# A change to a kernel

A Trainium2 kernel in Tile for eight cores. Each change is traced through the code before it is run; then its result is given, and at the end why.

## The inputs

From the reference program:

~~~python
D_MODEL = 1024
BATCH = 1
SEQ = 512
DEPTH = 1
MIX_WIDTH = D_MODEL
SSM_WIDTH = MIX_WIDTH // 2
ATTN_WIDTH = MIX_WIDTH - SSM_WIDTH
SSM_GROUP = 16
SSM_GROUPS = SSM_WIDTH // SSM_GROUP
SSM_STATE = 64
HEAD_DIM = 64
N_HEADS = ATTN_WIDTH // HEAD_DIM
IDX_HEADS = 8
IDX_DIM = 64
TOPK_MAX = 256
QBLOCK = 32
NUM_BUCKETS = 32
MAX_DISTANCE = 128
EPS = 1e-6
DT_MIN = 1e-3
DT_MAX = 1e-1
SPLITS = (SSM_WIDTH, SSM_WIDTH, ATTN_WIDTH, ATTN_WIDTH, ATTN_WIDTH, ATTN_WIDTH,
          IDX_HEADS * IDX_DIM, IDX_DIM, IDX_HEADS)
IN_WIDTH = 2 * SSM_WIDTH + 4 * ATTN_WIDTH + IDX_HEADS * IDX_DIM + IDX_DIM + IDX_HEADS
kernel_name = "hybrid_s5_dsa_parallel_heads"
~~~

The reference program's inputs, by name, type and shape, before any split over the cores:

~~~text
x: bfloat16 [1, 512, 1024]
c: bfloat16 [1, 1024]
rel_bias: bfloat16 [32, 8]
norm_g: bfloat16 [1, 1024]
w_ada: bfloat16 [1, 1024, 3072]
b_ada: bfloat16 [1, 3072]
w_in: bfloat16 [1, 1024, 3656]
q_gain: bfloat16 [1, 64]
k_gain: bfloat16 [1, 64]
a_re: bfloat16 [1, 32, 64]
a_im: bfloat16 [1, 32, 64]
log_dt: bfloat16 [1, 32]
b_re: bfloat16 [1, 32, 64, 16]
b_im: bfloat16 [1, 32, 64, 16]
c_re: bfloat16 [1, 32, 16, 64]
c_im: bfloat16 [1, 32, 16, 64]
d_skip: bfloat16 [1, 512]
w_glu: bfloat16 [1, 512, 512]
b_glu: bfloat16 [1, 512]
w_out: bfloat16 [1, 1024, 1024]
~~~

## The kernel

This version passes the check below. Parts that the changes do not touch are left out, as marked.

~~~python
import math
import ml_dtypes
import numpy as np
from concourse import bass, mybir
F32 = mybir.dt.float32
BF = mybir.dt.bfloat16
A = mybir.ActivationFunctionType
O = mybir.AluOpType
X = mybir.AxisListType.X
MESH = ("core_a", "core_b", "hbm")
GROUPS = [list(range(8))]
NEG = -1e30
MAGIC = 12582912.0
def input_shard_spec():
    return {
        "w_ada": (None, None, MESH),
        "b_ada": (None, MESH),
        "a_re": (None, MESH, None),
        "a_im": (None, MESH, None),
        "log_dt": (None, MESH),
        "b_re": (None, MESH, None, None),
        "b_im": (None, MESH, None, None),
# ... lines 23 to 48 left out
def kernel(tc, ins, outs):
# ... lines 50 to 60 left out
    with (
# ... lines 62 to 67 left out
        tc.tile_pool(name="dr", bufs=1, space=bass.MemoryType.DRAM) as dr,
        tc.manual_schedule(),
    ):
        def T(shape, dt, name):
            return sb.tile(shape, dt, name=name)
        def P(shape, dt, name):
            return pp.tile(shape, dt, name=name, tag="p")
        wz = T([128, 512], BF, "wz")
        v.memset(wz[:], 0.0)
        zt = pz.tile([128, 512], F32, name="zt")
        warm = zt[0:64, 384:512]
        def keep_warm(n, cols=128):
            for _ in range(n):
                t.matmul(warm[:, 0:cols], wz[:, 0:64], wz[:, 0:cols], start=True, stop=True)
# ... lines 82 to 87 left out
        vall = T([128, 8, 256], BF, "vall")
# ... lines 89 to 97 left out
        OH = T([33, 1024], BF, "OH")
        idf = T([128, 128], F32, "idf")
# ... lines 100 to 107 left out
        wR = T([128, 8, 256], BF, "wR")
        wr = w_in.rearrange("(k p) n -> p k n", p=128)
        def wcol(base):
            return wr[:, :, bass.ds(pid * 64 + base, 64)]
        are = T([128, 2], BF, "are")
# ... lines 113 to 118 left out
        dsk = T([128, 2], BF, "dsk")
        rb = T([33, 8], BF, "rb")
        gn = T([128, 1], BF, "gn")
# ... lines 122 to 128 left out
        slots = list(cc.sems)
        def bcast(pairs, kind, waits):
            r = slots.pop(0)
            n = 0
            for o_, i_ in pairs:
                if kind == "ag":
                    n += cc.remote_dma_broadcast_einops(o_, i_, remote_sem=r, repeat="R p f -> S p R f")
                else:
                    n += cc.remote_dma_broadcast_einops(o_, i_, remote_sem=r, rearrange="R p S f -> S p R f")
            cc.wait_inc(r, n, acquire=waits)
        def sl(ap):
            return ap.rearrange("p (S f) -> p S f", S=8)
# ... lines 141 to 167 left out
        one1 = T([1, 1], F32, "one1")
# ... lines 169 to 176 left out
        CL = T([128, 2, 2, 8, 32], BF, "CL")
# ... lines 178 to 210 left out
        NA = 9 + 128
        cyc = T([128, 2, 2, NA], F32, "cyc")
        cyr = T([128, 2, 2, NA], F32, "cyr")
        xT = T([128, 8, 512], BF, "xT")
        pts = [pl.tile([128, 4, 256], BF, name="pt", tag=f"L{kk}") for kk in range(4)]
        def xpose(i):
            for k in range(8):
                t.transpose(pts[i // 2 * 2 + k // 4][:, k % 4, 128 * (i % 2) : 128 * (i % 2) + 128], xs[:, i, 128 * k : 128 * k + 128], idb)
# ... lines 219 to 261 left out
        for j in range(4):
            sp.dma_start(out=dsk[32 * j : 32 * j + 32, :], in_=dkr)
        sp.dma_start(out=bgl[:], in_=ins["b_glu"][0].rearrange("(q p) -> p q", p=128))
        v.tensor_tensor(li[:], aim[:], dtt[:], O.mult)
        v.tensor_scalar(fr[:], li[:], 1.0 / (2 * math.pi), None, O.mult)
        v.tensor_scalar(ft[:], fr[:], MAGIC, MAGIC, O.add, O.subtract)
        v.tensor_tensor(fr[:], fr[:], ft[:], O.subtract)
        v.tensor_scalar(fr4[:], fr[:], 4.0, None, O.mult)
        v.tensor_scalar(ft4[:], fr4[:], MAGIC, MAGIC, O.add, O.subtract)
        v.tensor_tensor(fr4[:], fr4[:], ft4[:], O.subtract)
        def xt_evac(kk, half):
            c = slice(256 * half, 256 * half + 256)
            (s.copy if kk else v.tensor_copy)(xT[:, 4 * kk : 4 * kk + 4, c], pts[2 * half + kk][:])
        xpose(0)
        xoT = T([128, 8, 2, 64], BF, "xoT")
# ... lines 277 to 279 left out
        xpose(1)
        mv = T([128, 24], F32, "mv")
        s8 = T([128, 8], F32, "s8")
        shl = T([128, 8, 2], BF, "shl")
        msq = T([128, 8, 2], BF, "msq")
        v.tensor_copy(msq[:, :, 0], mall[:, :, 3])
        v.tensor_copy(mv[:].rearrange("p (r j) -> p r j", r=8), mall[:, :, 0:3])
        v.tensor_tensor(msq[:, :, 1], mall[:, :, 3], msq[:, :, 0], O.subtract)
        v.scalar_tensor_tensor(s8[:], mv[:, 8:16], 1.0, gb[:, 0:8], O.add, O.mult)
        v.tensor_copy(shl[:, :, 0], mv[:, 0:8])
        v.tensor_tensor(shl[:, :, 1], mv[:, 0:8], shl[:, :, 0], O.subtract)
        pms = P([128, 512], F32, "pms")
        for r in range(8):
            for hl in range(2):
                t.matmul(pms[:, 64 * r : 64 * r + 64], msq[:, r, hl : hl + 1].to_broadcast([128, 128]), id2b[:], start=hl == 0, stop=hl == 1)
        xt_evac(0, 0)
        v.tensor_tensor(lr[:], are[:], dtt[:], O.mult)
        for q in range(2):
            v.tensor_scalar(mag[:, q, :], jv, lr[:, q : q + 1], None, O.mult)
            v.tensor_scalar(cyc[:, q, 0, 0:9], jv, fr[:, q : q + 1], None, O.mult)
            v.tensor_scalar(cyc[:, q, 0, 9:NA], iom, fr4[:, q : q + 1], None, O.mult)
        xpose(2)
        keep_warm(10)
        lnm = T([128, 512], F32, "lnm")
        s.activation(lnm[:], pms[:], A.Ln, scale=1.0 / 1024, bias=epsc[:])
        ivr = T([2, 512], F32, "ivr")
        s.activation(ivr[:], lnm[0:2, :], A.Exp, scale=0.5)
        xt_evac(1, 0)
        ivh = T([2, 512], BF, "ivh")
        s.copy(ivh[:], ivr[:])
        rsb = T([128, 512], F32, "rsb")
        s.activation(rsb[:], lnm[:], A.Exp, scale=-0.5)
        ivl = T([2, 512], BF, "ivl")
        iv2 = T([1, 512], F32, "iv2")
        s.activation(mag[:], mag[:], A.Exp)
        tri = T([128, 2, 2, NA], F32, "tri")
        ftab = dr.tile([8, 1024], BF, name="ftab")
        fsb = T([8, 1024], BF, "fsb")
        bst = T([128, 4, 512], BF, "bst")
        def window(row, nrows):
            base = ftab[row : row + 1, bass.ds(448 - pid * 64, 512)]
            return bass.AP(base.tensor, base.offset, [[1, 64], [2048, nrows], [1, 512]], runtime_checks=base.runtime_checks,
                           dep_tracking_offset=ftab[row : row + 1, 0:512].offset)
        wAh = T([128, 8, 136], BF, "wAh")
        wAl = T([128, 8, 136], BF, "wAl")
        wBh = T([128, 8, 128], BF, "wBh")
        wBl = T([128, 8, 128], BF, "wBl")
        wRs = T([128, 8, 256], BF, "wRs")
        def lo_part(w, hi, lo, k):
            v.scalar_tensor_tensor(lo[:, k, :], w[:, k, :], s8[:, k : k + 1], hi[:, k, :], O.mult, O.subtract)
        def brow_mm(w, n):
            pb = P([2, n], F32, "pb")
            for k in range(8):
                t.matmul(pb[:], shl[:, k, :], w[:, k, :], start=k == 0, stop=k == 7)
            return pb
        def brow_split(pb, n, name):
            bh = T([2, n], BF, name + "h")
            bl = T([2, n], BF, name + "l")
            v.tensor_copy(bh[:], pb[:])
            v.tensor_tensor(bl[:], pb[:], bh[:], O.subtract)
            return bh, bl
        def proj(ps, hi, lo, k):
            t.matmul(ps, hi[:, k, 0:128], xT[:, k, :], start=k == 0, stop=False)
            t.matmul(ps, lo[:, k, 0:128], xT[:, k, :], start=False, stop=False)
        def hi_pool(w, hi, k):
            g.tensor_scalar(hi[:, k, :], w[:, k, :], s8[:, k : k + 1], 1.0, O.mult, O.mult)
        pbA = brow_mm(wA, 136)
        for k in range(8):
            hi_pool(wA, wAh, k)
        psA2 = [pl.tile([128, 512], F32, name="psA", tag=f"L{half}") for half in range(2)]
        psA = [p_[:, 0:256] for p_ in psA2]
        def projA(k, half):
            for w in (wAh, wAl):
                t.matmul(psA[half], w[:, k, 0:128], xT[:, k, 256 * half : 256 * half + 256], start=k == 0 and w is wAh, stop=False)
        pbB = None
        for k in range(8):
            lo_part(wA, wAh, wAl, k)
# ... lines 357 to 361 left out
        xt_evac(1, 1)
        s.preload_act_table_set("silu_and_others")
        v.tensor_scalar(cyc[:, :, 1, :], cyc[:, :, 0, :], 0.25, None, O.add)
        v.tensor_scalar(cyr[:], cyc[:], MAGIC, MAGIC, O.add, O.subtract)
        v.tensor_tensor(cyc[:], cyc[:], cyr[:], O.subtract)
        for k in range(4):
            hi_pool(wB, wBh, k)
        g.tensor_tensor(ivl[:], ivr[:], ivh[:], O.subtract)
        for k in range(4, 8):
            hi_pool(wB, wBh, k)
        s.activation(tri[:], cyc[:], A.Sin, scale=6.283185)
        for h in range(2):
            s.copy(xoT[:, 4 * h : 4 * h + 4, :, :],
                   pxo[:, :, 64 * h : 64 * h + 64].rearrange("p i (o q) -> p i o q", o=1).to_broadcast([128, 4, 2, 64]))
        bAh, bAl = brow_split(pbA, 136, "bA")
        pbB = brow_mm(wB, 128)
        for k in range(8):
            projA(k, 1)
        for half in range(2):
            c = slice(256 * half, 256 * half + 256)
            t.matmul(psA[half], bAh[:, 0:128], ivh[:, c], start=False, stop=False)
            t.matmul(psA[half], bAl[:, 0:128], ivh[:, c], start=False, stop=False)
            t.matmul(psA[half], bAh[:, 0:128], ivl[:, c], start=False, stop=True)
        qih = T([64, 512], BF, "qih")
        qil = T([64, 512], BF, "qil")
        kis = T([128, 512], BF, "kis")
        kih = T([128, 512], BF, "kih")
        lo_part(wB, wBh, wBl, 0)
        lo_part(wB, wBh, wBl, 1)
        lo_part(wB, wBh, wBl, 2)
        lo_part(wB, wBh, wBl, 3)
        ivo = T([2, 2, 2, 64], BF, "ivo")
        for d in range(2):
            v.tensor_copy(ivo[:, 0, d, :], ivh[:, bass.ds(pidv * 64, 64)])
            v.tensor_copy(ivo[:, 1, d, :], ivl[:, bass.ds(pidv * 64, 64)])
        for half in range(2):
            c = slice(256 * half, 256 * half + 256)
            s.copy(qih[:, c], psA[half][0:64, :])
            v.tensor_tensor(qil[:, c], psA[half][0:64, :], qih[:, c], O.subtract)
        bcast([(ist[0:64], sl(qih[:])), (ist[64:128], sl(qih[:])), (ilo[0:64], sl(qil[:])), (ilo[64:128], sl(qil[:]))], "a2a", [ist[:], ilo[:]])
        for half in range(2):
            c = slice(256 * half, 256 * half + 256)
            s.copy(kih[64:128, c], psA[half][64:128, :])
            v.tensor_tensor(kis[64:128, c], psA[half][64:128, :], kih[64:128, c], O.subtract)
        for half in range(2):
            c = slice(256 * half, 256 * half + 256)
            s.copy(kis[0:64, c], psA[half][64:128, :])
        for k in range(4, 8):
            lo_part(wB, wBh, wBl, k)
        v.tensor_copy(wg[64:128, 0, 0:2], kis[64:128, 0:2])
        s.preload_act_table_set("natural_log_exp_and_others")
        rsP = T([128, 128], F32, "rsP")
        rsH = T([128, 256], F32, "rsH")
        lam = T([128, 2, 2, 9], F32, "lam")
        for i in range(2):
            g.tensor_tensor(lam[:, :, i, :], mag[:], tri[:, :, i, 0:9], O.mult)
        for h in range(2):
            g.tensor_copy(rsH[64 * h : 64 * h + 64, :], rsb[64 * h : 64 * h + 64, 256 * h : 256 * h + 256])
        for k in range(8):
            hi_pool(wR, wRs, k)
        psB = pl.tile([128, 512], F32, name="psB", tag="L3")
        pwq = P([128, 8], F32, "pwq")
        ivo_h = ivo[:, 0].rearrange("p o q -> p (o q)")
        ivo_l = ivo[:, 1].rearrange("p o q -> p (o q)")
        wq = T([128, 4], F32, "wq")
        dw = T([128, 4, 64], F32, "dw")
        for k in range(8):
            for hl in (wAh, wAl):
                t.matmul(pwq[:], xoT[:, k].rearrange("p o q -> p (o q)"), hl[:, k, 128:136], start=k == 0 and hl is wAh, stop=False)
        t.matmul(pwq[:], ivo_h, bAh[:, 128:136], start=False, stop=False)
        t.matmul(pwq[:], ivo_h, bAl[:, 128:136], start=False, stop=False)
        t.matmul(pwq[:], ivo_l, bAh[:, 128:136], start=False, stop=True)
        for k in range(4):
            proj(psB[:], wBh, wBl, k)
        bBh, bBl = brow_split(pbB, 128, "bB")
        v.tensor_copy(wq[0:64, :], pwq[0:64, 0::2])
        v.tensor_copy(wq[64:128, :], pwq[64:128, 1::2])
        for hp in range(4):
            v.tensor_scalar(dw[:, hp, :], id2[:], wq[:, hp : hp + 1], None, O.mult)
        lmn = T([128, 2, 9], F32, "lmn")
        nr = T([128, 2], F32, "nr")
        kre = T([128, 2], F32, "kre")
        kim = T([128, 2], F32, "kim")
        v.tensor_tensor(tm[:], are[:], are[:], O.mult)
        v.tensor_tensor(tm2[:], aim[:], aim[:], O.mult)
        v.tensor_tensor(den[:], tm[:], tm2[:], O.add)
        v.reciprocal(den[:], den[:])
        v.tensor_scalar(lmn[:], lam[:, :, 1, :], -1.0, None, O.mult)
        v.tensor_scalar(nr[:], lam[:, :, 1, 1], 1.0, None, O.subtract)
        v.tensor_tensor(tm[:], lam[:, :, 0, 1], aim[:], O.mult)
        v.tensor_tensor(kim[:], lam[:, :, 0, 1], are[:], O.mult)
        v.tensor_tensor(kre[:], nr[:], are[:], O.mult)
        v.tensor_tensor(tm2[:], nr[:], aim[:], O.mult)
        v.tensor_tensor(kre[:], kre[:], tm[:], O.add)
        v.tensor_tensor(kim[:], kim[:], tm2[:], O.subtract)
        v.tensor_tensor(kre[:], kre[:], den[:], O.mult)
        v.tensor_tensor(kim[:], kim[:], den[:], O.mult)
        def b3(ap, n):
            return ap.rearrange("p (q o) -> p q o", o=1).to_broadcast([128, 2, n])
        Bre = T([128, 2, 16], F32, "Bre")
        Bim = T([128, 2, 16], F32, "Bim")
# ... lines 463 to 467 left out
        g.tensor_tensor(t17[:], bre[:], b3(kim[:], 16), O.mult)
        g.tensor_tensor(Bre[:], Bre[:], t16[:], O.subtract)
        g.tensor_tensor(Bim[:], Bim[:], t17[:], O.add)
        def cb5(ap, n):
            return ap.rearrange("p (o c) -> p o c", o=1).to_broadcast([128, n, 16])
        def lb(src, lo_, n):
            return src[:, lo_ : lo_ + n].rearrange("p (j o) -> p j o", o=1).to_broadcast([128, n, 16])
        def powers(e, q, dst, j0, nj, blk0, x_re, x_im):
            for part in range(2):
                ta = sb.tile([128, 5, 16], F32, name="ta", tag=f"ta{e is g}", bufs=2)
                tb = sb.tile([128, 5, 16], F32, name="tb", tag=f"tb{e is g}", bufs=2)
                a1, a2 = (x_re, x_im) if part == 0 else (x_im, x_re)
                neg = part == 1 and dst is CL
                e.tensor_tensor(ta[:, 0:nj, :], lb(lmn[:, q] if neg else lam[:, q, 1], j0, nj), cb5(a1, nj), O.mult)
                e.tensor_tensor(tb[:, 0:nj, :], lb(lam[:, q, 0], j0, nj), cb5(a2, nj), O.mult)
                op = O.add if (part == 1 and dst is Gd) else O.subtract
                for h2 in range(2):
                    r_ = slice(64 * h2, 64 * h2 + 64)
# ... lines 486 to 490 left out
        for h in range(2):
            t.matmul(psS[64 * h : 64 * h + 64, :], J2[0:64, 0:64], cst[:, 256 * h : 256 * h + 256], start=True, stop=False)
        rls = []
        def diag(hp, last=False):
            for h in range(2):
                t.matmul(psS[64 * h : 64 * h + 64, :], dw[:, hp, :], rls[hp][:, 256 * h : 256 * h + 256], start=False, stop=last)
        for hp in range(4):
            pr = pl.tile([128, 512], F32, name="pr", tag=f"L{(2, 0, 1, 2)[hp]}")
            for lo in range(2):
                for h2 in range(2):
                    h = 2 * hp + h2
                    o_ = pr[64 * h2 : 64 * h2 + 64, :]
                    if lo == 0:
                        t.matmul(o_, ist[:, h, :], kis[:], start=True, stop=False)
                    else:
                        t.matmul(o_, ilo[:, h, :], kis[:], start=False, stop=True)
            rl = sb.tile([128, 512], F32, name="rl", tag="rl", bufs=4)
            rls.append(rl)
            if hp % 2 == 0:
                s.activation(rl[:], pr[:], A.Relu)
            else:
                v.tensor_scalar(rl[:], pr[:], 0.0, None, O.max)
            if hp >= 1:
                diag(hp - 1)
            if hp < 3:
                proj(psB[:], wBh, wBl, 4 + hp)
        diag(3, True)
        proj(psB[:], wBh, wBl, 7)
        t.matmul(psB[:], bBh[:], ivh[:], start=False, stop=False)
        t.matmul(psB[:], bBl[:], ivh[:], start=False, stop=False)
        t.matmul(psB[:], bBh[:], ivl[:], start=False, stop=True)
        sqB = T([128, 512], F32, "sqB")
        s.activation(sqB[:], psB[:], A.Square)
        s.activation(iv2[:], ivr[0:1, :], A.Square)
        pct = P([128, 2, 32], BF, "pct")
        t.transpose(pct[:, 0, :], crl[:], idb[0:32, 0:32])
        t.transpose(pct[:, 1, :], cil[:], idb[0:32, 0:32])
        Ct = T([128, 2, 2, 16], F32, "Ct")
        pbR = brow_mm(wR, 256)
        bRh = T([2, 256], BF, "bRh")
        sco = T([128, 256], F32, "sco")
        scw = T([128, 256], F32, "scw")
        v.tensor_tensor(sco[:], psS, rsH[:], O.mult)
        hlB = T([128, 2, 512], BF, "hlB")
        inv = T([128, 512], F32, "inv")
        qn = T([128, 512], F32, "qn")
        gsc = T([128, 1], F32, "gsc")
        vloc = T([128, 4, 64], BF, "vloc")
        WT = T([128, 2, 2, 128], BF, "WT")
        t1C = T([128, 512], F32, "t1C")
        thC = T([128, 512], F32, "thC")
        siC = T([128, 512], BF, "siC")
        Xs = T([128, 2, 2, 128], F32, "Xs")
        G_ = T([128, 2, 2, 128], F32, "G_")
        xc = T([128, 2, 2, 128], F32, "xc")
        xsn = T([128, 2, 2, 128], F32, "xsn")
        Xp = T([128, 2, 2, 128], F32, "Xp")
        yc = T([128, 2, 2, 128], F32, "yc")
        ysn = T([128, 2, 2, 128], F32, "ysn")
        Tm = T([128, 2, 128], BF, "Tm")
        dskf = T([128, 2], F32, "dskf")
        gbc = T([128, 512], F32, "gbc")
        ps = {}
        pLs = []
        fills = {}
        gaps = []
        def trig(q, i):
            return tri[:, q, i, 9:NA].rearrange("p (o m) -> p o m", o=1).to_broadcast([128, 2, 128])
        def at(r):
            def deco(f):
                fills.setdefault(r, []).append(f)
                return f
            return deco
        ps["q"] = P([128, 512], F32, "pq")
        t.matmul(ps["q"][:], c64[:], iv2[:], start=True, stop=False)
        t.matmul(ps["q"][:], blk1[:], sqB[:], start=False, stop=True)
        s.copy(bRh[:], pbR[:])
        s.copy(Ct[:].rearrange("p r q c -> p r (q c)"), pct[:])
        for j in range(4):
            s.copy(rsP[32 * j : 32 * j + 32, :], rsb[32 * j : 32 * j + 32, j::4])
        s.activation(inv[:], ps["q"][:], A.Ln, scale=1.0 / 64)
        s.activation(inv[:], inv[:], A.Exp, scale=-0.5)
        s.preload_act_table_set("gelu_apprx_tanh_and_others")
        rsc = T([128, 4], F32, "rsc")
        prc = P([128, 4], F32, "prc")
        for i in range(4):
            t.matmul(prc[:, i : i + 1], rsb[0:1, 128 * i : 128 * i + 128], one1[:], start=True, stop=True)
        s.copy(rsc[:], prc[:])
        for n in range(2):
            pf = P([8, 512], F32, "pf")
            t.matmul(pf[:], rb[:], OH[:, 512 * n : 512 * n + 512], start=True, stop=True)
            s.copy(fsb[:, 512 * n : 512 * n + 512], pf[:])
        sp.dma_start(out=wg[:], in_=ins["w_glu"][0].rearrange("(q p) n -> p q n", p=128))
        wor = ins["w_out"][0].rearrange("(k p) n -> p k n", p=128)
        sp.dma_start(out=wo[:, 0:2, :], in_=wor[:, 0:2, :])
        sp.dma_start(out=ftab[0:8, :], in_=fsb[:])
        sp.dma_start(out=wo[:, 2:4, :], in_=wor[:, 2:4, :])
        for h2 in range(2):
            sp.dma_start(out=bst[64 * h2 : 64 * h2 + 64, :, :], in_=window(h2, 4))
        for i in range(2, 4):
            sp.dma_start(out=wo[:, 2 * i : 2 * i + 2, :], in_=wor[:, 2 * i : 2 * i + 2, :])
        U = T([128, 2, 128], BF, "U")
        psU = P([128, 2, 128], F32, "psU")
        for q in range(2):
            c0 = 192 + 32 * q
            for k in range(9):
                for j in range(4):
                    o_ = psU[32 * j : 32 * j + 32, q, :]
                    if k < 8:
                        t.matmul(o_, wRs[:, k, c0 : c0 + 32], xT[:, k, j::4], start=k == 0, stop=False, tile_position=(0, 32 * j))
                    else:
                        t.matmul(o_, bRh[:, c0 : c0 + 32], ivh[:, j::4], start=False, stop=True, tile_position=(0, 32 * j))
        v.tensor_scalar(gsc[0:64, :], gn[0:64, :], 0.125, None, O.mult)
        v.tensor_copy(gsc[64:128, :], gn[64:128, :])
        psV = P([128, 4, 64], F32, "psV")
        for i in range(4):
            for k in range(8):
                t.matmul(psV[:, i, :], xT[:, k, 128 * i : 128 * i + 128], wRs[:, k, 0:64], start=k == 0, stop=False)
            t.matmul(psV[:, i, :], ivh[:, 128 * i : 128 * i + 128], bRh[:, 0:64], start=False, stop=True)
        for i in range(4):
            s.activation(vloc[:, i, :], psV[:, i, :], A.Copy, scale=rsc[:, i : i + 1])
        pwt = P([128, 2, 2, 128], BF, "pwt")
        for q in range(2):
            for r in range(2):
                t.transpose(pwt[:, q, r, :], Gd[:, q, r].rearrange("p j c -> p (j c)"), idb)
        s.copy(WT[:], pwt[:])
        def piece(e):
            def deco(f):
                gaps.append((e, f))
                return f
            return deco
        def chunks(e, n, w, f, after=None):
            for i in range(n):
                @piece(e)
                def _(i=i):
                    f(slice(w * i, w * i + w))
                    if i == n - 1 and after:
                        after()
        for q in range(2):
            for part in range(2):
                ca = T([128, 5, 16], F32, f"ca{q}{part}")
                cb_ = T([128, 5, 16], F32, f"cb{q}{part}")
                @piece(4)
                def _(q=q, part=part, ca=ca, cb_=cb_):
                    a1, a2 = (Ct[:, 0, q, :], Ct[:, 1, q, :]) if part == 0 else (Ct[:, 1, q, :], Ct[:, 0, q, :])
                    v.tensor_tensor(ca[:], lb(lmn[:, q] if part else lam[:, q, 1], 0, 5), cb5(a1, 5), O.mult)
                    v.tensor_tensor(cb_[:], lb(lam[:, q, 0], 0, 5), cb5(a2, 5), O.mult)
                @piece(4)
                def _(q=q, part=part, ca=ca, cb_=cb_):
                    for h2 in range(2):
                        r_ = slice(64 * h2, 64 * h2 + 64)
                        v.tensor_tensor(CL[r_, q, part, 3:8, 16 * h2 : 16 * h2 + 16], ca[r_], cb_[r_], O.subtract)
        def after_u():
            ps["X"] = P([128, 2, 2, 128], F32, "pX")
            for q in range(2):
                for r in range(2):
                    t.matmul(ps["X"][:, q, r, :], WT[:, q, r, :], U[:, q, :], start=True, stop=True)
            s.copy(Xs[:], ps["X"][:])
            psC = P([128, 512], F32, "psC")
            ps["C"] = psC
            for k in range(8):
                t.matmul(psC[:], wRs[:, k, 64:192], xT[:, k, :], start=k == 0, stop=False)
            t.matmul(psC[:], bRh[:, 64:192], ivh[:], start=False, stop=True)
            ps["gt"] = P([128, 512], F32, "pgt")
            for k in range(8):
                h, i = k // 4, k % 4
                t.matmul(ps["gt"][64 * h : 64 * h + 64, 128 * i : 128 * i + 128], mv[:, 16 + k : 17 + k].to_broadcast([128, 64]), idf[:], start=True, stop=True)
            pT = P([128, 2, 128], F32, "pT")
            ps["T"] = pT
            for q in range(2):
                for r in range(2):
                    for j in range(4):
                        t.matmul(pT[32 * j : 32 * j + 32, q, :], Gd[:, q, r, 3, :],
                                 CL[:, q, r, 3 - j : 7 - j, :].rearrange("p j c -> p (j c)"),
                                 start=r == 0, stop=r == 1, tile_position=(0, 32 * j))
        @piece(8)
        def _():
            v.tensor_tensor(U[:], psU[:], rsP[:].rearrange("p (o m) -> p o m", o=1).to_broadcast([128, 2, 128]), O.mult)
            after_u()
        def after_qn():
            s.copy(hlB[:, 0, :], qn[:])
            g.tensor_tensor(hlB[:, 1, :], qn[:], hlB[:, 0, :], O.subtract)
            bcast([(qst[0:64], sl(hlB[0:64, 0, :])), (qst[64:128], sl(hlB[0:64, 0, :])), (qlo[:], sl(hlB[0:64, 1, :]))],
                  "a2a", [qst[:], qlo[:]])
            bcast([(kst[0:64], hlB[64:128, 0, :]), (kst[64:128], hlB[64:128, 1, :])], "ag", [kst[:]])
            bcast([(vall[:], vloc[:].rearrange("p i d -> p (i d)"))], "ag", [vall[:]])
            for q in range(2):
                g.tensor_tensor(xc[:, q], Xs[:, q], trig(q, 1), O.mult)
                g.tensor_tensor(xsn[:, q], Xs[:, q], trig(q, 0), O.mult)
                g.tensor_tensor(Xp[:, q, 0], xc[:, q, 0], xsn[:, q, 1], O.add)
                g.tensor_tensor(Xp[:, q, 1], xc[:, q, 1], xsn[:, q, 0], O.subtract)
        chunks(9, 4, 128, lambda c: v.scalar_tensor_tensor(qn[:, c], psB[:, c], gsc[:], inv[:, c], O.mult, O.mult), after_qn)
        for q in range(2):
            @piece(13)
            def _(q=q):
                if q == 0:
                    v.tensor_copy(dskf[:], dsk[:])
                v.scalar_tensor_tensor(Tm[:, q, :], idf[:], dskf[:, q : q + 1], ps["T"][:, q, :], O.mult, O.add)
        def after_t1():
            s.activation(thC[:], t1C[:], A.Tanh, scale=0.5)
            s.copy(gbc[:], ps["gt"][:])
        chunks(15, 4, 128, lambda c: v.tensor_tensor(t1C[:, c], ps["C"][:, c], rsb[:, c], O.mult), after_t1)
        def scan(e, q, r):
            @piece(e)
            def _():
                v.tensor_tensor_scan(G_[:, q, r, :], mag[:, q, 4:5].to_broadcast([128, 128]), Xp[:, q, r, :], 0.0, O.mult, O.add)
                if r == 1:
                    g.tensor_tensor(yc[:, q], G_[:, q], trig(q, 1), O.mult)
                    g.tensor_tensor(ysn[:, q], G_[:, q], trig(q, 0), O.mult)
                    g.tensor_tensor(Sp[:, q, 0, 1:128], yc[:, q, 0, 0:127], ysn[:, q, 1, 0:127], O.subtract)
                    g.tensor_tensor(Sp[:, q, 1, 1:128], yc[:, q, 1, 0:127], ysn[:, q, 0, 0:127], O.add)
        for r in range(2):
            scan(20, 0, r)
        def after_si():
            bcast([(szb[0:64, 1:9], sl(siC[0:64, :])), (szb[64:128, 0:8], sl(siC[0:64, :])),
                   (sab[0:64, 1:9], sl(siC[64:128, :])), (sab[64:128, 0:8], sl(siC[64:128, :]))],
                  "a2a", [szb[:], sab[:]])
        chunks(21, 4, 128, lambda c: v.scalar_tensor_tensor(siC[:, c], thC[:, c], 1.0, t1C[:, c], O.add, O.mult), after_si)
        for r in range(2):
            scan(26, 1, r)
        @at(10)
        def _():
            for hp in range(4):
                pL = pl.tile([128, 512], F32, name="pL", tag=f"L{hp}")
                pLs.append(pL)
                for lo in range(2):
                    for h2 in range(2):
                        h = 2 * hp + h2
                        o_ = pL[64 * h2 : 64 * h2 + 64, :]
                        if lo == 0:
                            t.matmul(o_, qst[:, h, :], kst[:, h, :], start=True, stop=False)
                        else:
                            t.matmul(o_, qlo[:, h, :], kst[0:64, h, :], start=False, stop=False)
                t.matmul(pL[:], J2, bst[:, hp, :], start=False, stop=False)
        yT = T([128, 8, 64], BF, "yT")
# ... lines 726 to 732 left out
        def ssm_out():
            pY = P([64, 512], F32, "pY")
            pYv = pY[:].rearrange("c (m j) -> c j m", j=4)
            for j in range(4):
                for r in range(3):
                    for q in range(2):
                        o_ = pYv[32 * q : 32 * q + 32, j, :]
                        if r == 0:
                            t.matmul(o_, Tm[:, q, 32 * j : 32 * j + 32], U[:, q, :], start=True, stop=False, tile_position=(0, 32 * q))
                        else:
                            t.matmul(o_, CL[:, q, r - 1, 4 + j, :], Sp[:, q, r - 1, :], start=False, stop=r == 2, tile_position=(0, 32 * q))
            s.activation(zT[:], pY[:], A.Gelu_apprx_tanh)
            bcast([(zb[0:64, 1:9], sl(zT[:])), (zb[64:128, 0:8], sl(zT[:]))], "a2a", [zb[:]])
            g.tensor_scalar(bgh[:], bgl[:], 0.5, 1.0, O.mult, O.mult)
            s.preload_act_table_set("exp_and_others")
        srt = T([128, 128], F32, "srt")
        e2f = T([64, 2, 64], F32, "e2f")
        v.tensor_copy(e2f[:], idf[0:64, 0:64].rearrange("p (o q) -> p o q", o=1).to_broadcast([64, 2, 64]))
        cur = sco
        def gap(n, every=False):
            while gaps and gaps[0][0] <= n or gaps and every:
                e = gaps.pop(0)
                e[1]()
                if not every and not (gaps and gaps[0][0] == e[0] == 4 and len(gaps) % 2):
                    break
        for r in range(16):
            m8 = srt[:, 8 * r : 8 * r + 8]
            v.max(out=m8, in_=cur[:])
            gap(2 * r)
            if r < 15:
                v.match_replace(scw[:], m8, cur[:], -3e38)
                cur = scw
                gap(2 * r + 1)
            for f in fills.get(r, ()):
                f()
            if r == 14:
                ssm_out()
            if 12 <= r < 15:
                t.matmul(warm[:, 0:8], onf[:, 0:64], m8, start=True, stop=True)
                keep_warm(10)
        gap(0, True)
        psh = P([64, 128], F32, "psh")
        t.matmul(psh[:], idf[64:128, 64:128], srt[64:128, :], start=True, stop=True)
        keep_warm(6)
        mrg = T([64, 129], F32, "mrg")
# ... lines 778 to 782 left out
        pth = P([128, 1], F32, "pth")
        t.matmul(pth[:], e2f[:].rearrange("p o q -> p (o q)"), thr[:], start=True, stop=True)
        keep_warm(6)
        thr2 = T([128, 1], F32, "thr2")
# ... lines 787 to 789 left out
        for hp in range(4):
# ... lines 791 to 796 left out
        PT = T([128, 4, 4, 128], BF, "PT")
        pya = zt[:, 0:256].rearrange("p (a b) -> p a b", a=4)
        def att_max(hp):
            v.tensor_reduce(nm[:, hp : hp + 1], pLs[hp][:], X, O.max, negate=True)
            s.activation(pe[:, hp, :], pLs[hp][:], A.Exp, bias=nm[:, hp : hp + 1], accum_out=sm[:, hp : hp + 1])
        def att_t(hp):
            v.reciprocal(rd[:, hp : hp + 1], sm[:, hp : hp + 1])
            v.tensor_scalar(pe[:, hp, :], pe[:, hp, :], rd[:, hp : hp + 1], None, O.mult)
            pPT = P([128, 4, 128], BF, "pPT")
            for kt in range(4):
                t.transpose(pPT[:, kt, :], pe[:, hp, 128 * kt : 128 * kt + 128], idb)
            keep_warm(4)
            if hp % 2 == 0:
                s.copy(PT[:, hp], pPT[:])
            else:
                v.tensor_copy(PT[:, hp], pPT[:])
        def att_v(hp):
            for kt in range(4):
                for h2 in range(2):
                    h = 2 * hp + h2
                    t.matmul(pya[64 * h2 : 64 * h2 + 64, hp, :], vall[:, h, 64 * kt : 64 * kt + 64],
                             PT[:, hp, kt, 64 * h2 : 64 * h2 + 64], start=kt == 0, stop=kt == 3)
        att_max(0)
# ... lines 820 to 834 left out
        for c in range(4):
            s.activation(thG[:, c, :], pG[:, c, :], A.Tanh, scale=0.5, bias=bgh[:, c : c + 1])
        v.scalar_tensor_tensor(zg[:], thG[:], 1.0, zv, O.add, O.mult)
        v.scalar_tensor_tensor(yT[:, 0:4, :], zg[:], 0.25, szv, O.mult, O.mult)
        v.scalar_tensor_tensor(yT[:, 4:8, :], pya[:], 0.5, sav, O.mult, O.mult)
# ... lines 840 to 842 left out
        for n in range(2):
            po = pl.tile([128, 256], F32, name="po", tag=f"L{n}")
            for k in range(8):
                for h in range(2):
                    c0 = 512 * h + 256 * n
                    t.matmul(po[64 * h : 64 * h + 64, :], yT[:, k, :], wo[:, k, c0 : c0 + 256], start=k == 0, stop=k == 7)
            v.tensor_tensor(of[:, 256 * n : 256 * n + 256], po[:], gbc[:, 256 * n : 256 * n + 256], O.mult)
            v.tensor_tensor(ob[:, n, :], of[:, 256 * n : 256 * n + 256], xo[:, 256 * n : 256 * n + 256], O.add)
            bcast([(oall[:, n], ob[:, n, :])], "ag", [oall[:, n]])
            for h in range(2):
                (sp if h == 0 else s).dma_start(out=orr[h, n], in_=oall[64 * h : 64 * h + 64, n])
        cc_cm.__exit__(None, None, None)
~~~

## The check

Each version is built for the chip and then run in the instruction-level simulator with its race detector on. The run must end, and the outputs must be finite and agree with the reference within bounds. A version can fail by a data race, a semaphore race, a deadlock, NaN or inf, wrong values, a read of memory that it has not written, or a refusal by the build. The simulator fills memory that was never written with NaN and refuses most reads of bytes that still belong to an earlier tile. Tile gives a tile its slot at its first write; tiles of one tag take their slots in the order in which the code first writes them, while other ready work may be reordered; a deadlock over slots is found when the kernel is built.

## Change 1, to the kernel above

~~~diff
--- before.py
+++ after.py
@@ -431,8 +431,10 @@
         t.matmul(pwq[:], ivo_h, bAh[:, 128:136], start=False, stop=False)
         t.matmul(pwq[:], ivo_h, bAl[:, 128:136], start=False, stop=False)
         t.matmul(pwq[:], ivo_l, bAh[:, 128:136], start=False, stop=True)
-        for k in range(4):
-            proj(psB[:], wBh, wBl, k)
+        pbR = brow_mm(wR, 256)
+        proj(psB[:], wBh, wBl, 0)
+        bRh = T([2, 256], BF, "bRh")
+        s.copy(bRh[:], pbR[:])
         bBh, bBl = brow_split(pbB, 128, "bB")
         v.tensor_copy(wq[0:64, :], pwq[0:64, 0::2])
         v.tensor_copy(wq[64:128, :], pwq[64:128, 1::2])
@@ -513,9 +515,10 @@
             if hp >= 1:
                 diag(hp - 1)
             if hp < 3:
-                proj(psB[:], wBh, wBl, 4 + hp)
+                proj(psB[:], wBh, wBl, 1 + hp)
         diag(3, True)
-        proj(psB[:], wBh, wBl, 7)
+        for k in range(4, 8):
+            proj(psB[:], wBh, wBl, k)
         t.matmul(psB[:], bBh[:], ivh[:], start=False, stop=False)
         t.matmul(psB[:], bBl[:], ivh[:], start=False, stop=False)
         t.matmul(psB[:], bBh[:], ivl[:], start=False, stop=True)
@@ -526,8 +529,6 @@
         t.transpose(pct[:, 0, :], crl[:], idb[0:32, 0:32])
         t.transpose(pct[:, 1, :], cil[:], idb[0:32, 0:32])
         Ct = T([128, 2, 2, 16], F32, "Ct")
-        pbR = brow_mm(wR, 256)
-        bRh = T([2, 256], BF, "bRh")
         sco = T([128, 256], F32, "sco")
         scw = T([128, 256], F32, "scw")
         v.tensor_tensor(sco[:], psS, rsH[:], O.mult)
@@ -564,18 +565,25 @@
         ps["q"] = P([128, 512], F32, "pq")
         t.matmul(ps["q"][:], c64[:], iv2[:], start=True, stop=False)
         t.matmul(ps["q"][:], blk1[:], sqB[:], start=False, stop=True)
-        s.copy(bRh[:], pbR[:])
         s.copy(Ct[:].rearrange("p r q c -> p r (q c)"), pct[:])
         for j in range(4):
             s.copy(rsP[32 * j : 32 * j + 32, :], rsb[32 * j : 32 * j + 32, j::4])
         s.activation(inv[:], ps["q"][:], A.Ln, scale=1.0 / 64)
         s.activation(inv[:], inv[:], A.Exp, scale=-0.5)
-        s.preload_act_table_set("gelu_apprx_tanh_and_others")
         rsc = T([128, 4], F32, "rsc")
-        prc = P([128, 4], F32, "prc")
-        for i in range(4):
-            t.matmul(prc[:, i : i + 1], rsb[0:1, 128 * i : 128 * i + 128], one1[:], start=True, stop=True)
-        s.copy(rsc[:], prc[:])
+        U = T([128, 2, 128], BF, "U")
+        psU = pl.tile([128, 2, 128], F32, name="psU", tag="L0")
+        for q in range(2):
+            c0 = 192 + 32 * q
+            for k in range(9):
+                for j in range(4):
+                    o_ = psU[32 * j : 32 * j + 32, q, :]
+                    if k < 8:
+                        t.matmul(o_, wRs[:, k, c0 : c0 + 32], xT[:, k, j::4], start=k == 0, stop=False, tile_position=(0, 32 * j))
+                    else:
+                        t.matmul(o_, bRh[:, c0 : c0 + 32], ivh[:, j::4], start=False, stop=True, tile_position=(0, 32 * j))
+        v.tensor_scalar(gsc[0:64, :], gn[0:64, :], 0.125, None, O.mult)
+        v.tensor_copy(gsc[64:128, :], gn[64:128, :])
         for n in range(2):
             pf = P([8, 512], F32, "pf")
             t.matmul(pf[:], rb[:], OH[:, 512 * n : 512 * n + 512], start=True, stop=True)
@@ -589,26 +597,6 @@
             sp.dma_start(out=bst[64 * h2 : 64 * h2 + 64, :, :], in_=window(h2, 4))
         for i in range(2, 4):
             sp.dma_start(out=wo[:, 2 * i : 2 * i + 2, :], in_=wor[:, 2 * i : 2 * i + 2, :])
-        U = T([128, 2, 128], BF, "U")
-        psU = P([128, 2, 128], F32, "psU")
-        for q in range(2):
-            c0 = 192 + 32 * q
-            for k in range(9):
-                for j in range(4):
-                    o_ = psU[32 * j : 32 * j + 32, q, :]
-                    if k < 8:
-                        t.matmul(o_, wRs[:, k, c0 : c0 + 32], xT[:, k, j::4], start=k == 0, stop=False, tile_position=(0, 32 * j))
-                    else:
-                        t.matmul(o_, bRh[:, c0 : c0 + 32], ivh[:, j::4], start=False, stop=True, tile_position=(0, 32 * j))
-        v.tensor_scalar(gsc[0:64, :], gn[0:64, :], 0.125, None, O.mult)
-        v.tensor_copy(gsc[64:128, :], gn[64:128, :])
-        psV = P([128, 4, 64], F32, "psV")
-        for i in range(4):
-            for k in range(8):
-                t.matmul(psV[:, i, :], xT[:, k, 128 * i : 128 * i + 128], wRs[:, k, 0:64], start=k == 0, stop=False)
-            t.matmul(psV[:, i, :], ivh[:, 128 * i : 128 * i + 128], bRh[:, 0:64], start=False, stop=True)
-        for i in range(4):
-            s.activation(vloc[:, i, :], psV[:, i, :], A.Copy, scale=rsc[:, i : i + 1])
         pwt = P([128, 2, 2, 128], BF, "pwt")
         for q in range(2):
             for r in range(2):
@@ -630,12 +618,12 @@
             for part in range(2):
                 ca = T([128, 5, 16], F32, f"ca{q}{part}")
                 cb_ = T([128, 5, 16], F32, f"cb{q}{part}")
-                @piece(4)
+                @piece(5)
                 def _(q=q, part=part, ca=ca, cb_=cb_):
                     a1, a2 = (Ct[:, 0, q, :], Ct[:, 1, q, :]) if part == 0 else (Ct[:, 1, q, :], Ct[:, 0, q, :])
                     v.tensor_tensor(ca[:], lb(lmn[:, q] if part else lam[:, q, 1], 0, 5), cb5(a1, 5), O.mult)
                     v.tensor_tensor(cb_[:], lb(lam[:, q, 0], 0, 5), cb5(a2, 5), O.mult)
-                @piece(4)
+                @piece(5)
                 def _(q=q, part=part, ca=ca, cb_=cb_):
                     for h2 in range(2):
                         r_ = slice(64 * h2, 64 * h2 + 64)
@@ -646,15 +634,6 @@
                 for r in range(2):
                     t.matmul(ps["X"][:, q, r, :], WT[:, q, r, :], U[:, q, :], start=True, stop=True)
             s.copy(Xs[:], ps["X"][:])
-            psC = P([128, 512], F32, "psC")
-            ps["C"] = psC
-            for k in range(8):
-                t.matmul(psC[:], wRs[:, k, 64:192], xT[:, k, :], start=k == 0, stop=False)
-            t.matmul(psC[:], bRh[:, 64:192], ivh[:], start=False, stop=True)
-            ps["gt"] = P([128, 512], F32, "pgt")
-            for k in range(8):
-                h, i = k // 4, k % 4
-                t.matmul(ps["gt"][64 * h : 64 * h + 64, 128 * i : 128 * i + 128], mv[:, 16 + k : 17 + k].to_broadcast([128, 64]), idf[:], start=True, stop=True)
             pT = P([128, 2, 128], F32, "pT")
             ps["T"] = pT
             for q in range(2):
@@ -663,33 +642,48 @@
                         t.matmul(pT[32 * j : 32 * j + 32, q, :], Gd[:, q, r, 3, :],
                                  CL[:, q, r, 3 - j : 7 - j, :].rearrange("p j c -> p (j c)"),
                                  start=r == 0, stop=r == 1, tile_position=(0, 32 * j))
-        @piece(8)
-        def _():
-            v.tensor_tensor(U[:], psU[:], rsP[:].rearrange("p (o m) -> p o m", o=1).to_broadcast([128, 2, 128]), O.mult)
-            after_u()
+            psC = pl.tile([128, 512], F32, name="psC", tag="L2")
+            ps["C"] = psC
+            for k in range(8):
+                t.matmul(psC[:], wRs[:, k, 64:192], xT[:, k, :], start=k == 0, stop=False)
+            t.matmul(psC[:], bRh[:, 64:192], ivh[:], start=False, stop=True)
+            s.preload_act_table_set("gelu_apprx_tanh_and_others")
+            prc = P([128, 4], F32, "prc")
+            for i in range(4):
+                t.matmul(prc[:, i : i + 1], rsb[0:1, 128 * i : 128 * i + 128], one1[:], start=True, stop=True)
+            s.copy(rsc[:], prc[:])
+            psV = pl.tile([128, 4, 64], F32, name="psV", tag="L1")
+            for i in range(4):
+                for k in range(8):
+                    t.matmul(psV[:, i, :], xT[:, k, 128 * i : 128 * i + 128], wRs[:, k, 0:64], start=k == 0, stop=False)
+                t.matmul(psV[:, i, :], ivh[:, 128 * i : 128 * i + 128], bRh[:, 0:64], start=False, stop=True)
+            for i in range(4):
+                s.activation(vloc[:, i, :], psV[:, i, :], A.Copy, scale=rsc[:, i : i + 1])
+            ps["gt"] = P([128, 512], F32, "pgt")
+            for k in range(8):
+                h, i = k // 4, k % 4
+                t.matmul(ps["gt"][64 * h : 64 * h + 64, 128 * i : 128 * i + 128], mv[:, 16 + k : 17 + k].to_broadcast([128, 64]), idf[:], start=True, stop=True)
         def after_qn():
             s.copy(hlB[:, 0, :], qn[:])
             g.tensor_tensor(hlB[:, 1, :], qn[:], hlB[:, 0, :], O.subtract)
             bcast([(qst[0:64], sl(hlB[0:64, 0, :])), (qst[64:128], sl(hlB[0:64, 0, :])), (qlo[:], sl(hlB[0:64, 1, :]))],
                   "a2a", [qst[:], qlo[:]])
             bcast([(kst[0:64], hlB[64:128, 0, :]), (kst[64:128], hlB[64:128, 1, :])], "ag", [kst[:]])
-            bcast([(vall[:], vloc[:].rearrange("p i d -> p (i d)"))], "ag", [vall[:]])
             for q in range(2):
                 g.tensor_tensor(xc[:, q], Xs[:, q], trig(q, 1), O.mult)
                 g.tensor_tensor(xsn[:, q], Xs[:, q], trig(q, 0), O.mult)
                 g.tensor_tensor(Xp[:, q, 0], xc[:, q, 0], xsn[:, q, 1], O.add)
                 g.tensor_tensor(Xp[:, q, 1], xc[:, q, 1], xsn[:, q, 0], O.subtract)
         chunks(9, 4, 128, lambda c: v.scalar_tensor_tensor(qn[:, c], psB[:, c], gsc[:], inv[:, c], O.mult, O.mult), after_qn)
-        for q in range(2):
-            @piece(13)
-            def _(q=q):
-                if q == 0:
-                    v.tensor_copy(dskf[:], dsk[:])
-                v.scalar_tensor_tensor(Tm[:, q, :], idf[:], dskf[:, q : q + 1], ps["T"][:, q, :], O.mult, O.add)
+        @piece(13)
+        def _():
+            v.tensor_tensor(U[:], psU[:], rsP[:].rearrange("p (o m) -> p o m", o=1).to_broadcast([128, 2, 128]), O.mult)
+            after_u()
         def after_t1():
             s.activation(thC[:], t1C[:], A.Tanh, scale=0.5)
             s.copy(gbc[:], ps["gt"][:])
-        chunks(15, 4, 128, lambda c: v.tensor_tensor(t1C[:, c], ps["C"][:, c], rsb[:, c], O.mult), after_t1)
+            bcast([(vall[:], vloc[:].rearrange("p i d -> p (i d)"))], "ag", [vall[:]])
+        chunks(17, 4, 128, lambda c: v.tensor_tensor(t1C[:, c], ps["C"][:, c], rsb[:, c], O.mult), after_t1)
         def scan(e, q, r):
             @piece(e)
             def _():
@@ -699,13 +693,19 @@
                     g.tensor_tensor(ysn[:, q], G_[:, q], trig(q, 0), O.mult)
                     g.tensor_tensor(Sp[:, q, 0, 1:128], yc[:, q, 0, 0:127], ysn[:, q, 1, 0:127], O.subtract)
                     g.tensor_tensor(Sp[:, q, 1, 1:128], yc[:, q, 1, 0:127], ysn[:, q, 0, 0:127], O.add)
+        for q in range(2):
+            @piece(19)
+            def _(q=q):
+                if q == 0:
+                    v.tensor_copy(dskf[:], dsk[:])
+                v.scalar_tensor_tensor(Tm[:, q, :], idf[:], dskf[:, q : q + 1], ps["T"][:, q, :], O.mult, O.add)
         for r in range(2):
-            scan(20, 0, r)
+            scan(21, 0, r)
         def after_si():
             bcast([(szb[0:64, 1:9], sl(siC[0:64, :])), (szb[64:128, 0:8], sl(siC[0:64, :])),
                    (sab[0:64, 1:9], sl(siC[64:128, :])), (sab[64:128, 0:8], sl(siC[64:128, :]))],
                   "a2a", [szb[:], sab[:]])
-        chunks(21, 4, 128, lambda c: v.scalar_tensor_tensor(siC[:, c], thC[:, c], 1.0, t1C[:, c], O.add, O.mult), after_si)
+        chunks(23, 4, 128, lambda c: v.scalar_tensor_tensor(siC[:, c], thC[:, c], 1.0, t1C[:, c], O.add, O.mult), after_si)
         for r in range(2):
             scan(26, 1, r)
         @at(10)
@@ -753,7 +753,7 @@
             while gaps and gaps[0][0] <= n or gaps and every:
                 e = gaps.pop(0)
                 e[1]()
-                if not every and not (gaps and gaps[0][0] == e[0] == 4 and len(gaps) % 2):
+                if not every and not (gaps and gaps[0][0] == e[0] == 5 and len(gaps) % 2):
                     break
         for r in range(16):
             m8 = srt[:, 8 * r : 8 * r + 8]
~~~

### Trace

1. The diff, hunk by hunk.
 - pwq block: `pbR = brow_mm(wR, 256)` and `s.copy(bRh[:], pbR[:])` arrive here, and only `proj` k=0 stays. Tag "p", bank L3.
 - hp loop: `proj` k=1..3 inside, k=4..7 after `diag(3, True)`.
 - The old `pbR`/`bRh` lines go.
 - pq block: the gelu preload and `prc` leave. `psU` moves here from tag "p" to "L0", with `gsc`.
 - The old `psU` and `psV` blocks go.
 - CL pieces: label 4 becomes 5.
 - `after_u`: pT comes first, then `psC` (L2), the preload, `prc`, `psV` (L1) and `pgt`. The U piece(8) is removed.
 - `after_qn`: loses the `vall` broadcast and keeps the rest.
 - U piece: re-added with label 13, placed after the qn chunks. `after_t1` gains the `vall` broadcast. t1C goes from 15 to 17.
 - Tm: 13 to 19, placed before the scans. First scans 20 to 21, si 21 to 23.
 - `gap`: the constant 4 becomes 5.

2. Does the early `pbR` read something unwritten? It reads `shl`, written near `xpose(1)`, and `wR`, whose load is in left-out lines but which `hi_pool(wR, wRs, k)` already reads earlier in the code. `bRh` is allocated before its copy. The reads of `pbB` and `pwq` follow in the code, and none of them needs `pbR`. Even if `pbR` must take the slot of `pbB`, the split of `pbB` on the vector queue depends only on earlier PE work. No cycle appears.

3. Does the split of the `proj` calls lose a term? k=0 runs with `start=k == 0`, then hp=0,1,2 give k=1,2,3, then 4..7, then the three bias matmuls, the last with `stop=True`. All eight terms occur once. `psB` has its own tag L3, so no other `start` falls in its bank. The PSUM page of the Trainium skill states that a first matmul clears bits only in the bank and quadrants it writes. This closes.

4. The tags L0 to L2. `pr` uses L2, L0, L1, L2 for hp=0..3. `psU` follows hp=1's `pr` on L0, read by the rl evacuation. `psV` follows hp=2's on L1, `psC` hp=3's on L2. The next users are the `pL` tiles at `@at(10)`, so it is enough that the readers of `psU`, `psV`, `psC` and `psB` are emitted before r=10 ends. That requires the gap schedule.

5. The gap schedule by hand. The list in append order is: 8 pieces of label 5, 4 qn (9), U (13), 4 t1C (17), 2 Tm (19), 2 scans (21), 4 si (23), 2 scans (26), 27 in all from the printed lines. Each gap pops one piece unless the parity clause pairs label-5 pieces.
 - n=5: 27 to 26, even, break.
 - n=6: to 25, odd, continue, to 24. n=7: to 22. n=8: to 20.
 - n=9: the eighth piece, 19 left; the next label is 9, break.
 - n=10 to 13: qn chunks, with `after_qn` in n=13.
 - n=14: U and `after_u`. n=15 and 16: nothing.
 - n=17 to 20: t1C. n=21, 22: Tm. n=23, 24: scans of q=0. n=25 to 28: si. n=29, 30: scans of q=1.
 A piece hidden in lines 726 to 732 would be appended after these. It would change the pairing, making qn 9 to 12 and U 13, but not the order.

6. For the `pL` tiles: `@at(10)` runs after gap(21). By then `psU` was read at 14, `psV` at 14, `psC` at 17 to 20, `psB` at 10 to 13. The slot question of step 4 closes with no cycle.

7. Does every moved producer still precede its readers? `after_qn` keeps
 `g.tensor_tensor(xc[:, q], Xs[:, q], trig(q, 1), O.mult)` and `g.tensor_tensor(xsn[:, q], Xs[:, q], trig(q, 0), O.mult)`.
 The only printed writer of `Xs` is `s.copy(Xs[:], ps["X"][:])` in `after_u`. `Xs` is allocated by `T([128, 2, 2, 128], F32, "Xs")` among names with no fill.
 In the version before, U had label 8 and stood ahead of qn, running at n=9, while `after_qn` ran at n=13, so the copy came first. Now `after_qn` is at n=13 and `after_u` at n=14. The gpsimd read is traced before any write of the tile, so no dependency can make it wait for the later copy; the copy becomes a write after that read. On either pairing of step 5 qn precedes U, because the list is popped from its front. The read of `Xs` meets bytes that nothing has written under that name. `Xp` then feeds both scans, so the fault reaches the output unless it is refused at once.

8. Is `Sp` complete at `ssm_out()`? That call comes at r=14 after gap(29). The q=1, r=1 scan, whose body writes `Sp[:, 1, :, 1:128]`, is popped at n=30, in r=15. The PE read of `Sp[:, q, r - 1, :]` for q=1 therefore also precedes its write. Before the change that scan ran at n=27. Whether `Sp` has an initial fill is not printed. This is a second fault, later in the run.

9. Remaining places. The order of `bcast` calls stays ist, qst, kst, vall, si, zb, oall, so `slots.pop(0)` hands out the same semaphores. The tanh set is preloaded at n=14, before `A.Tanh` at n=20 and after the Ln and Exp on `inv`. `vloc` is written at n=14, before its broadcast at n=20. `CL` is complete at n=9, before pT reads it at n=14. The U multiply has one PSUM input, which the PSUM page of the Trainium skill allows on VectorE. On "p", pX, pT, prc, pgt and pY are each evacuated without needing a later one. These close.

10. Weighing. The `Xs` read in step 7 is certain from the list order and comes first; the `Sp` read in step 8 follows it. The forecast is a read of a tile not yet written. If the read is let through instead, the fill value would show as NaN, the less likely label.

Verdict before the run: it reads memory that it has not written, or goes out of bounds (chance of passing: 3 in 100).

### Result

The version read memory that it had not written, or went out of bounds.

~~~text
concourse.bass_interp.WorkerFailure: Worker process crashed during simulation: 1 (exit code 1), 2 (exit code 1), 3 (exit code 1), 4 (exit code 1), 5 (exit code 1), 6 (exit code 1)
Worker 1 raised RuntimeError: Attempt to read data for sbuf tensor Xs_747 (id: 142) accessed memory that's uninitialized
(The other workers' errors are in this exception's `raised`, and on stderr.)
~~~

## Trying a fix

Step 7 found it: `Xs_747` is read by the Pool loop in `after_qn` before `after_u` copies it. The loop has to follow that copy. Step 8's late q=1 scans need mending too; t1C label 15 uses idle gaps and brings them to n=27 and 28.

~~~diff
--- before.py
+++ after.py
@@ -635,4 +635,9 @@
                     t.matmul(ps["X"][:, q, r, :], WT[:, q, r, :], U[:, q, :], start=True, stop=True)
             s.copy(Xs[:], ps["X"][:])
+            for q in range(2):
+                g.tensor_tensor(xc[:, q], Xs[:, q], trig(q, 1), O.mult)
+                g.tensor_tensor(xsn[:, q], Xs[:, q], trig(q, 0), O.mult)
+                g.tensor_tensor(Xp[:, q, 0], xc[:, q, 0], xsn[:, q, 1], O.add)
+                g.tensor_tensor(Xp[:, q, 1], xc[:, q, 1], xsn[:, q, 0], O.subtract)
             pT = P([128, 2, 128], F32, "pT")
             ps["T"] = pT
@@ -670,9 +675,4 @@
                   "a2a", [qst[:], qlo[:]])
             bcast([(kst[0:64], hlB[64:128, 0, :]), (kst[64:128], hlB[64:128, 1, :])], "ag", [kst[:]])
-            for q in range(2):
-                g.tensor_tensor(xc[:, q], Xs[:, q], trig(q, 1), O.mult)
-                g.tensor_tensor(xsn[:, q], Xs[:, q], trig(q, 0), O.mult)
-                g.tensor_tensor(Xp[:, q, 0], xc[:, q, 0], xsn[:, q, 1], O.add)
-                g.tensor_tensor(Xp[:, q, 1], xc[:, q, 1], xsn[:, q, 0], O.subtract)
         chunks(9, 4, 128, lambda c: v.scalar_tensor_tensor(qn[:, c], psB[:, c], gsc[:], inv[:, c], O.mult, O.mult), after_qn)
         @piece(13)
@@ -684,5 +684,5 @@
             s.copy(gbc[:], ps["gt"][:])
             bcast([(vall[:], vloc[:].rearrange("p i d -> p (i d)"))], "ag", [vall[:]])
-        chunks(17, 4, 128, lambda c: v.tensor_tensor(t1C[:, c], ps["C"][:, c], rsb[:, c], O.mult), after_t1)
+        chunks(15, 4, 128, lambda c: v.tensor_tensor(t1C[:, c], ps["C"][:, c], rsb[:, c], O.mult), after_t1)
         def scan(e, q, r):
             @piece(e)
~~~

The Pool loop now follows the only printed write of `Xs`, and `Xp` is ready before the first scan. t1C runs at 15 to 18, Tm at 19 and 20, scans at 21 and 22, si at 23 to 26, the last scans at 27 and 28, so `Sp` precedes `ssm_out()`. A hidden piece would still fit at 29. Slot order on "p" is unchanged. The left-out lines carry the remaining risk, so a pass is likely. Chance of passing: 88 in 100.

The patched version passed the check.

The pass confirms that the two moves together let this program run; it was not run on a chip. It cures the `Xs` fault: the Pool reads now depend on the copy. Label 15, the value before the change, takes back one relabelling and brings the `vall` broadcast from n=20 to n=18. No run tested the label alone, so its need for `Sp` rests on the recount.

## Why change 1 failed

The rule that decides is from the code and the check: pieces run in list order, Tile by itself makes a read depend only on writes traced before it, and the simulator refuses most reads of unwritten memory, this Pool read of an SBUF tile among them.

Before the change, U stood ahead of the four qn chunks, and that order alone protected the Pool loop at the end of `after_qn`.

The same rule covers `Sp`: `ssm_out()` is a fixed call after gap(29), so the scans of q=1 must be popped by then. Before the change they ran at n=26 and 27.

A chip would be harmed too: by the code, `Xp` would be formed from leftover bytes and feed both scans (not run).

The trace in hindsight. Step 7 decided it, and its schedule in step 5 recounts correctly. Step 1 is loose in "pT comes first": in `after_u` the `ps["X"]` matmuls and the `Xs` copy still stand ahead of `pT`. Step 3 is false in "`psB` has its own tag L3": `pts` and the last `pL` use L3 too. What holds is that `pts` was evacuated earlier and `pL` comes after the qn reads of `psB`.

Step 8's second fault is correct for the printed pieces but was never seen in a run: the first run stopped earlier, and the patched version no longer has it. Whether `Sp` has an initial fill lies in left-out lines; if it has one, the early read would take the fill in place of the scan's values, which is still a fault.

Step 9's slot claim for "p" needs no buffer count: in the printed code, none of the evacuations that it names waits on a later "p" tile. The patched version keeps that slot order, and it builds and runs.

To carry over. When queued pieces are reordered, list for each callback the tiles it reads and recount, with the real pop rule, that the piece writing each tile runs first. Check the last pieces against any fixed call such as `ssm_out()` too.
